# Two transformer blocks with differential, delta and stick-breaking attention and routed experts

A Trainium2 kernel in Tile, and a series of changes to it. Each change is traced through the code, then its result is given.

The kernel runs a first gated attention block, then `moe`, then `second_block`, on 512 tokens kept as four token tiles of 128 rows. In `moe`, `router` computes slot positions, and a loop over 16 pairs of experts gathers token rows, packs them by TensorE transposes, runs `experts` and adds the results to `x1` with `combine`. Inside `experts`, `mid` runs halfway through the first matmul group and dispatches later pairs, `fill` packs the next pair, and `late` adds the previous pair to token tile 0; the loop adds tiles 1 to 3 after `split_out`. PSUM is divided into four "acc" banks in `K.psd` and three "b" banks and one "ob" bank in `K.psb`. Semaphores and slot waits follow from the accesses in code order, and `issue_after` adds ordering on one engine only.

## The inputs

The reference program's inputs, by name, type and shape:

~~~text
x: float32 [1, 512, 1024]
norm1_g: float32 [1, 1024]
w_in: float32 [1, 1024, 5120]
v_norm_g: float32 [1, 8, 128]
w_s: float32 [1, 8, 128, 128]
b_s: float32 [1, 8, 128]
q_norm_g: float32 [1, 64]
k_norm_g: float32 [1, 64]
lambda_q1: float32 [1, 64]
lambda_k1: float32 [1, 64]
lambda_q2: float32 [1, 64]
lambda_k2: float32 [1, 64]
sub_norm_g: float32 [1, 128]
w_up_a: float32 [1, 1024, 1024]
w_up_b: float32 [1, 1024, 1024]
w_gate: float32 [1, 1024, 2048]
b_gate: float32 [1, 2048]
w_out: float32 [1, 1024, 1024]
norm2_g: float32 [1, 1024]
w_rg: float32 [1, 1024, 4]
b_rg: float32 [1, 4]
w_re: float32 [1, 1024, 32]
b_re: float32 [1, 32]
w1: float32 [1, 32, 1024, 256]
w3: float32 [1, 32, 1024, 256]
w2: float32 [1, 32, 256, 1024]
norm_gain_2: float32 [1, 1024]
w_in_2: float32 [1, 1024, 6152]
b_gate_2: float32 [1, 2048]
conv_w_2: float32 [1, 4, 1536]
a_log_2: float32 [1, 4]
dt_bias_2: float32 [1, 4]
dn_out_gain_2: float32 [1, 128]
sb_q_gain_2: float32 [1, 64]
sb_k_gain_2: float32 [1, 64]
w_up_a_2: float32 [1, 512, 1024]
w_up_b_2: float32 [1, 512, 1024]
w_out_2: float32 [1, 1024, 1024]
~~~

## The kernel

This version passes the check below. Parts that the changes do not touch are left out, as marked.

~~~python
import math
from contextlib import ExitStack, contextmanager, nullcontext
import concourse.bass as bass
import concourse.tile as tile
from concourse import mybir
from concourse._compat import with_exitstack
from concourse.masks import make_identity
F = mybir.dt.float32
R = mybir.dt.float32r
I32 = mybir.dt.int32
BF = mybir.dt.bfloat16
AF = mybir.ActivationFunctionType
OP = mybir.AluOpType
AX = mybir.AxisListType
PSUM = bass.MemoryType.PSUM
P = 128
EPS = 1e-6
NEG = -1.0e30
class Ctx:
    pass
@contextmanager
def prio(K, value):
    old = K.tc.cur_priority
    K.tc.cur_priority = value
    yield
    K.tc.cur_priority = old
def rsqrt_newton(K, out, src, scale, n, tag):
    eng = K.nc.vector
    v = K.sm.tile([P, n], F, name=f"rv_{tag}", tag=f"rv{tag}")
    y = K.sm.tile([P, n], F, name=f"ry_{tag}", tag=f"ry{tag}")
    t = K.sm.tile([P, n], F, name=f"rt_{tag}", tag=f"rt{tag}")
# ... lines 32 to 40 left out
def split_scaled(K, H, L, src, gain):
    K.nc.scalar.activation(H, src, AF.Copy, scale=gain)
    return K.nc.vector.scalar_tensor_tensor(L, src, gain, H.bitcast(F), op0=OP.mult, op1=OP.subtract)
def split_plain(K, H, L, src, eng=None):
    with K.tc.issue_after(K.h_after.ins) if K.h_after is not None else nullcontext():
        K.last_h = K.nc.scalar.copy(H, src)
    return (eng or K.nc.vector).tensor_sub(L, src, H.bitcast(F))
def load_w(K, W, n0, width, nk, name, hook=None):
    parts = []
    for q in range(0, nk, 4):
        raw = K.wp.tile([P, 4, width], F, name=f"raw_{name}_{q}", tag="raw", bufs=K.nraw)
        with K.tc.issue_after(K.load_after.ins) if K.load_after is not None else nullcontext():
            K.nc.sync.dma_start(raw, W[q * P:(q + 4) * P, n0:n0 + width].rearrange("(c p) n -> p c n", p=P))
        parts.append(raw)
        if q == 0 and hook is not None:
            hook()
    return parts
def dense(K, xs, W, n0, nk, evac, name, stationary="x", width=512, hook=None):
    nc = K.nc
    raws = load_w(K, W, n0, width, nk, name, hook)
    acc = [K.psd.tile([P, 512], F, name=f"acc_{name}_{t}", tag="acc") for t in range(4)]
    for k in range(0, nk, 2):
        wHL = K.wp.tile([P, 2, 2, width], R, name=f"wHL_{name}_{k}", tag="wHL", bufs=K.nwh)
        wH, wL = wHL[:, 0], wHL[:, 1]
        split_plain(K, wH, wL, raws[k // 4][:, k % 4:k % 4 + 2], nc.gpsimd if k // 2 in K.pool_split else None)
        for kk in range(2):
            d = k + kk
            H, L = xs(d)
# ... lines 69 to 81 left out
def transpose_x(K, x, rcol, gcol, hs, name):
    nc = K.nc
    src = [K.t8.tile([P, 4, 512], F, name=f"xn_{name}{n}", tag="t8") for n in range(2)]
# ... lines 85 to 87 left out
    for d in range(8):
        ps = K.psb.tile([P, 512], F, name=f"psT_{name}_{d}", tag="b", bufs=3)
        for t in range(4):
            nc.tensor.transpose(ps[:, t * P:t * P + P], src[d // 4][:, t, (d % 4) * P:(d % 4) * P + P], K.ident)
        H, L = hs(d)
        split_scaled(K, H, L, ps, gcol[:, d:d + 1])
def row_rms(K, src, out, name, both=False, big=None):
    nc = K.nc
    ss = K.sm.tile([P, 4, 2], F, name=f"ss_{name}", tag="ss")
    for t in range(4):
        for half in range(2):
            if big is not None:
                junk = big[:, t]
            else:
                junk = K.sp.tile([P, 512], F, name=f"junk_{name}_{half}_{t}", tag=("junk", "jo")[half if both else 0],
# ... lines 103 to 108 left out
    s1 = K.sm.tile([P, 4], F, name=f"s1_{name}", tag="s1")
    nc.vector.tensor_add(s1, ss[:, :, 0], ss[:, :, 1])
    rsqrt_newton(K, out, s1, 1.0 / 1024, 4, name)
def const_cols(K, I, name, entries, dma):
    nc = K.nc
    rows = K.cp.tile([P, P], F, name=f"crows_{name}", tag="crows")
    cols = K.cp.tile([P, P], F, name=f"ccols_{name}")
# ... lines 116 to 123 left out
    ps = K.psb.tile([P, P], F, name=f"ps_cc{name}", tag="b", bufs=3)
    nc.tensor.transpose(ps, rows, K.ident)
    nc.vector.tensor_copy(cols, ps)
def consts_early(K, I):
    K.ident = K.cp.tile([P, P], F, name="ident")
    make_identity(K.nc, K.ident)
    K.c_off = {}
    def colf(key, j=0, n=1):
        t, o = K.c_off[key]
        return t[:, o + j:o + j + n]
    K.cc = colf
    const_cols(K, I, "a", [("g1", I["norm1_g"][0].rearrange("(c p) -> c p", p=P))], K.nc.scalar)
def consts(K, I):
    nc = K.nc
    def seg(nm):
        return I[nm][0].rearrange("(c p) -> c p", p=P)
# ... lines 140 to 147 left out
def alibi(K):
    nc = K.nc
    base_i = K.sp.tile([P, 512], I32, name="base_i", tag="junk", bufs=2)
    nc.gpsimd.iota(base_i, [[1, 512]], base=-384, channel_multiplier=-1)
    base = K.cp.tile([P, 512], F, name="alibi")
    nc.gpsimd.tensor_copy(base, base_i)
    nc.gpsimd.affine_select(out=base, in_=base, pattern=[[-1, 512]], base=384, channel_multiplier=1,
                            compare_op=OP.is_ge, fill=NEG)
    return base
def neg_lambda(K, I):
    nc = K.nc
    lamv = K.sp.tile([P, 4, 64], F, name="lamv", tag="junk", bufs=2)
    for j, nm in enumerate(("lambda_q1", "lambda_k1", "lambda_q2", "lambda_k2")):
        nc.sync.dma_start(lamv[:, j], I[nm].to_broadcast((P, 64)))
    lp = K.sm.tile([P, 2, 64], F, name="lamp")
    nc.vector.tensor_mul(lp, lamv[:, 0::2], lamv[:, 1::2])
    ls = K.sm.tile([P, 2], F, name="lams")
    nc.vector.tensor_reduce(ls, lp, axis=AX.X, op=OP.add)
    nc.scalar.activation(ls, ls, AF.Exp)
    K.alog = K.cp.tile([P, 2, 4], F, name="alog")
# ... lines 168 to 170 left out
    nlam = K.sm.tile([P, 1], F, name="nlam")
    nc.vector.scalar_tensor_tensor(nlam, ls[:, 1:2], -0.2, ls[:, 0:1], op0=OP.add, op1=OP.subtract)
    return nlam
def first_attention(K, I, hs, filler):
# ... lines 175 to 177 left out
    def load_half(hh):
        tok = {}
        ssq = {}
        for nm, n0 in (("q", 2048), ("k", 3072)):
            T = K.t8.tile([P, 4, 512], F, name=f"{nm}tok{hh}", tag="t8")
            ss = K.sm.tile([P, 4, 8], F, name=f"ss{nm}{hh}")
            def ev(t, acc, T=T, ss=ss, nm=nm):
                nc.scalar.copy(T[:, t], acc)
                junk = K.sp.tile([P, 512], F, name=f"jk{nm}{hh}{t}", tag="junk", bufs=2)
                nc.scalar.activation(junk, acc, AF.Square)
                nc.vector.tensor_reduce(ss[:, t], junk.rearrange("p (g d) -> p g d", d=64), axis=AX.X, op=OP.add)
# ... lines 189 to 193 left out
            r = K.sm.tile([P, 32], F, name=f"r{nm}{hh}")
# ... lines 195 to 199 left out
        V = K.t8.tile([P, 4, 512], F, name=f"vtok{hh}", tag="t8")
        def evv(t, acc):
            if t % 2:
                nc.scalar.copy(V[:, t], acc)
            else:
                nc.vector.tensor_copy(V[:, t], acc)
        dense(K, hs, w_in, 4096 + 512 * hh, 8, evv, f"v{hh}")
        return tok["q"], tok["k"], V
    def scores(hh, j, Q, Kt):
        h = 4 * hh + j
        cs = slice(j * P, j * P + P)
        qk = K.t8r.tile([P, 4, 512], R, name=f"qkT{h}", tag="t8r")
        for i, (src, g) in enumerate(((Q, "gq"), (Kt, "gk"))):
            ps = K.psb.tile([P, 512], F, name=f"psqk{h}_{i}", tag="b", bufs=3)
# ... lines 214 to 216 left out
        bias = K.sp.tile([P, 512], F, name=f"bias{h}", tag="bias", bufs=2)
        nc.vector.tensor_scalar_mul(bias, base, 2.0 ** -(h + 1))
        s = K.sp.tile([P, 2, 1280], F, name=f"s{h}", tag="s", bufs=2)
        mx = K.sm.tile([P, 4, 2], F, name=f"mx{h}", tag="mx", bufs=2)
        sums = K.sm.tile([P, 2, 4], F, name=f"sums{h}", tag="sums", bufs=2)
        offs = [0, 128, 384, 768]
        for b in range(4):
            Ln = P * (b + 1)
            bs = slice(b * P, b * P + P)
            pss = [K.psb.tile([P, 512], F, name=f"pss{h}_{b}_{c}", tag="b", bufs=3) for c in range(2)]
# ... lines 227 to 239 left out
        rec = K.sm.tile([P, 2, 4], F, name=f"rec{h}", tag="rec", bufs=2)
        nc.vector.reciprocal(rec, sums)
        coef = K.sm.tile([P, 4], F, name=f"coef{h}", tag="coef", bufs=2)
        nc.vector.scalar_tensor_tensor(coef, sums[:, 0], K.nlam, rec[:, 1], op0=OP.mult, op1=OP.mult)
        return h, cs, s, rec, coef, offs
    def mix(st, V, O):
        h, cs, s, rec, coef, offs = st
        pso = K.psb.tile([P, 4, P], F, name=f"pso{h}", tag="ob", bufs=1)
        for b in range(4):
# ... lines 249 to 251 left out
            pst = K.psb.tile([P, 4, P], F, name=f"psaT{h}_{b}", tag="b", bufs=3)
            for kb in range(b + 1):
                nc.tensor.transpose(pst[:, kb], s[:, 0, offs[b] + kb * P:offs[b] + kb * P + P], K.ident)
            aT = K.sp.tile([P, 4, P], F, name=f"aT{h}_{b}", tag="aT", bufs=2)
# ... lines 256 to 262 left out
    def finish(hh, O):
        ss = K.sm.tile([P, 4, 4], F, name=f"sso{hh}")
        for t in range(4):
            junk = K.sp.tile([P, 512], F, name=f"jo{hh}{t}", tag="jo", bufs=1)
            nc.scalar.activation(junk, O[:, t], AF.Square)
            nc.vector.tensor_reduce(ss[:, t], junk.rearrange("p (g d) -> p g d", d=P), axis=AX.X, op=OP.add)
        r = K.sm.tile([P, 16], F, name=f"ro{hh}")
# ... lines 270 to 273 left out
    def yb_half(hh, O):
        H = K.t8.tile([P, 4, 512], R, name=f"ybH{hh}", tag="t8")
        L = K.t8.tile([P, 4, 512], R, name=f"ybL{hh}", tag="t8")
        for j in range(4):
            ps = K.psb.tile([P, 512], F, name=f"psyb{hh}{j}", tag="b", bufs=3)
            for t in range(4):
                nc.tensor.transpose(ps[:, t * P:t * P + P], O[:, t, j * P:j * P + P], K.ident)
            split_scaled(K, H[:, j], L[:, j], ps, K.cc("gsub"))
        return H, L
    halves = []
    tok = load_half(0)
    for hh in range(2):
# ... lines 286 to 288 left out
        if True:
            O = K.t8.tile([P, 4, 512], F, name=f"otok{hh}", tag="t8")
# ... lines 291 to 301 left out
def gate_values(K, I, hs):
    nc = K.nc
    Vs = []
    for n in range(2):
        V = K.t8.tile([P, 4, 512], F, name=f"va{n}", tag="t8")
        ss = K.sm.tile([P, 4, 4], F, name=f"ssva{n}")
        def ev(t, acc):
            nc.scalar.copy(V[:, t], acc)
            junk = K.sp.tile([P, 512], F, name=f"jva{n}{t}", tag="junk", bufs=2)
            nc.scalar.activation(junk, acc, AF.Square)
            nc.vector.tensor_reduce(ss[:, t], junk.rearrange("p (g d) -> p g d", d=P), axis=AX.X, op=OP.add)
        dense(K, hs, I["w_in"][0], 1024 + 512 * n, 8, ev, f"va{n}")
        r = K.sm.tile([P, 16], F, name=f"rva{n}")
# ... lines 315 to 320 left out
def gating(K, I, hs, Vs):
    nc = K.nc
    wb = K.t8r.tile([P, 2, 8, P], F, name="wsbs", tag="t8r")
    nc.gpsimd.dma_start(wb[:, 0], I["w_s"][0].rearrange("g t s -> t g s"))
    nc.gpsimd.dma_start(wb[:, 1], I["b_s"].to_broadcast((P, 8, P)))
    wsT = K.t8r.tile([P, 8, P], F, name="wsT", tag="t8r")
    for q in range(2):
        ps = K.psb.tile([P, 4, P], F, name=f"pswsT{q}", tag="b", bufs=3)
# ... lines 329 to 334 left out
    for n in range(2):
        z = K.sp.tile([P, 4, 512], F, name=f"z{n}", tag="s", bufs=2)
        for gg in range(4):
            g = 4 * n + gg
            ps = K.psb.tile([P, 4, P], F, name=f"psz{g}", tag="b", bufs=3)
# ... lines 340 to 344 left out
        H = K.t8.tile([P, 4, 512], R, name=f"yaH{n}", tag="t8")
        L = K.t8.tile([P, 4, 512], R, name=f"yaL{n}", tag="t8")
        def evu(t, acc):
            nc.vector.tensor_mul(z[:, t], acc, z[:, t])
            split_plain(K, H[:, t], L[:, t], z[:, t])
# ... lines 350 to 352 left out
def gate_unit(K, hs, Wg, g0, bkey, n, br, pool, tag):
    nc = K.nc
    g = pool.tile([P, 4, 512], F, name=f"g_{bkey}{br}{n}", tag=tag)
    def evg(t, acc):
        with after(K):
            nc.scalar.activation(g[:, t], acc, AF.Tanh, bias=K.cc(bkey, 8 * br + 4 * n + t), scale=0.5)
        nc.vector.tensor_scalar(g[:, t], g[:, t], 0.5, 0.5, op0=OP.mult, op1=OP.add)
    dense(K, hs, Wg, g0 + 1024 * br + 512 * n, 8, evg, f"g{bkey}{br}{n}", stationary="w")
    return g
def up_unit(K, ys, Wu, nk, g, m, bkey, n, br):
    nc = K.nc
    def evu(t, acc):
        if br == 0:
            nc.vector.tensor_mul(m[:, t], acc, g[:, t])
        else:
            nc.vector.tensor_mul(g[:, t], acc, g[:, t])
            nc.vector.tensor_add(m[:, t], m[:, t], g[:, t])
    dense(K, ys, Wu, 512 * n, nk, evu, f"up{bkey}{br}{n}", stationary="w")
def split_merged(K, ms, bkey):
    out = []
    for n in range(2):
        H = K.t8.tile([P, 4, 512], R, name=f"mH_{bkey}{n}", tag="t8")
        L = K.t8.tile([P, 4, 512], R, name=f"mL_{bkey}{n}", tag="t8")
        for t in range(0, 4, 2):
            split_plain(K, H[:, t:t + 2], L[:, t:t + 2], ms[n][:, t:t + 2])
        out.append((H, L))
    return out
def sel(pairs):
    return lambda d: (pairs[d // 4][0][:, d % 4], pairs[d // 4][1][:, d % 4])
def first_block(K, I, dbg):
# ... lines 383 to 385 left out
    for half in range(2):
        t = K.t8.tile([P, 4, 512], F, name=f"x{half}", tag="t8")
# ... lines 388 to 392 left out
    r = K.sm.tile([P, 4], F, name="r1")
    row_rms(K, xs, r, "n1", True)
    h = []
    for half in range(2):
        h.append((K.t8.tile([P, 4, 512], R, name=f"hH{half}", tag="t8"),
                  K.t8.tile([P, 4, 512], R, name=f"hL{half}", tag="t8")))
# ... lines 399 to 405 left out
    for n in range(2):
        m = K.sp.tile([P, 4, 512], F, name=f"m1{n}", tag="s", bufs=2)
# ... lines 408 to 413 left out
def out_and_logits(K, I, m, xr):
    nc = K.nc
    wr = K.cp.tile([P, 8, 36], F, name="wr")
    K.br = K.cp.tile([P, 36], F, name="br")
# ... lines 418 to 423 left out
    gg = K.t8r.tile([P, 2, 1024], F, name="g2b", tag="t8r")
    K.g2b = gg[:, 0]
    nc.scalar.dma_start(K.g2b, I["norm2_g"].to_broadcast((P, 1024)))
    G2 = K.t8r.tile([P, 2, 1024], F, name="G2", tag="t8r")
# ... lines 428 to 430 left out
    K.h2d = K.dp.tile([512, 1024], F, name="x1d")
    K.ss2 = K.sm.tile([P, 4, 2], F, name="ss_n2")
    K.pre = {}
    K.n_ring = 0
    def prefetch(k):
        K.pre[k] = pair_weights(K, I, k)
    x1, K.lgh = [], []
    for n in range(2):
        xo = K.t8.tile([P, 4, 512], F, name=f"x1_{n}", tag="t8")
        nc.gpsimd.dma_start(xo, xr[:, :, 512 * n:512 * n + 512])
        if m is not None:
            def ev(t, acc):
                nc.vector.tensor_add(xo[:, t], acc, xo[:, t])
# ... lines 444 to 448 left out
        xT = K.sp.tile([P, 4, 512], F, name=f"x1T{n}", tag="s", bufs=2)
        for d in range(4):
            ps = K.psb.tile([P, 512], F, name=f"psx1T{n}{d}", tag="b", bufs=3)
# ... lines 452 to 457 left out
        for t in range(4):
            junk = K.sp.tile([P, 512], F, name=f"jn2{n}{t}", tag="jo", bufs=1)
            nc.scalar.activation(junk, xo[:, t], AF.Square, accum_out=K.ss2[:, t, n:n + 1])
        if n:
            r2 = K.sm.tile([P, 4], F, name="r2")
            s2 = K.sm.tile([P, 4], F, name="s2_n2")
# ... lines 464 to 466 left out
        lgh = K.sm.tile([P, 4, 36], F, name=f"lgh{n}")
        psl = K.psb.tile([P, 4, 36], F, name=f"pslog{n}", tag="ob", bufs=1)
# ... lines 469 to 478 left out
        for q in range(0, 4, 2):
            xg = K.sp.tile([P, 2, 512], F, name=f"x1g{n}{q}", tag="aT", bufs=2)
# ... lines 481 to 484 left out
def router_consts(K):
    nc, V = K.nc, K.nc.vector
    it = K.sp.tile([P, 2, P], I32, name="it", tag="junk", bufs=2)
# ... lines 488 to 490 left out
    K.slot = K.cp.tile([P, P], F, name="slot")
    V.tensor_copy(K.slot, it[:, 0])
    K.pj = K.cp.tile([P, 9], F, name="pj")
    V.tensor_copy(K.pj, it[:, 1, 0:9])
    pf = K.pj[:, 0:1]
    K.mh = K.cp.tile([P, 2], F, name="mh")
    V.tensor_scalar(K.mh[:, 0:1], pf, 64.0, None, op0=OP.is_lt)
    V.tensor_scalar(K.mh[:, 1:2], pf, 64.0, None, op0=OP.is_ge)
    K.Cb = K.cp.tile([P, 4, 16, 11], BF, name="Cb")
# ... lines 500 to 502 left out
    K.ustr = K.cp.tile([P, 2, P], BF, name="ustr")
    V.tensor_sub(K.ustr[:, 0], K.uinc, K.ident)
    V.tensor_copy(K.ustr[:, 1], K.ones)
def router(K, hook):
    nc = K.nc
    r2 = K.r2
    scr = K.sp.tile([P, 2560], F, name="rscr", tag="s", bufs=2)
# ... lines 510 to 522 left out
    V = nc.vector
    def bc(a, shape):
        return a.to_broadcast((P,) + shape)
# ... lines 526 to 529 left out
    def first_max(src, n, mx, oh, fi):
        g = src.shape[2]
        V.tensor_reduce(mx, src, axis=AX.X, op=OP.max)
        V.tensor_tensor(oh, src, bc(mx.unsqueeze(3), (4, g, n)), op=OP.is_equal)
        V.tensor_mul(oh, oh, bc(jf[:, :n].unsqueeze(1).unsqueeze(1), (4, g, n)))
        V.tensor_reduce(fi, oh, axis=AX.X, op=OP.min)
        V.tensor_tensor(oh, oh, bc(fi.unsqueeze(3), (4, g, n)), op=OP.is_equal)
# ... lines 537 to 541 left out
    le2 = tmp(4, 4, 8)
    V.scalar_tensor_tensor(le2, oh1, NEG, le, op0=OP.mult, op1=OP.add)
    first_max(lgg, 4, gm, ohg, tmp(4, 1))
    first_max(le2, 8, m2, oh2, tmp(4, 4))
# ... lines 546 to 549 left out
    M = K.sm.tile([P, 4, 32], BF, name="Mcount")
# ... lines 551 to 553 left out
    psp = K.psb.tile([P, 5, 32], F, name="pspos", tag="b", bufs=3)
# ... lines 555 to 559 left out
    K.posm = K.cp.tile([P, 4, 32], F, name="posm")
    big = tmp(4, 32)
    V.tensor_scalar(big.rearrange("p t e -> p (t e)"), Mv, -1.0e6, 1.0e6, op0=OP.mult, op1=OP.add)
    V.tensor_add(K.posm, big, psp[:, 0:4])
    def parts(src, out, n, eng):
        for i in range(3):
            eng.tensor_copy(out(i), src if n is None else bc(src.unsqueeze(2), (4, n)))
            if i < 2:
                eng.tensor_sub(src, src, out(i) if n is None else out(i)[:, :, 0])
    rp = tmp(4)
    nc.gpsimd.tensor_copy(rp, r2)
    parts(rp, lambda i: K.Cb[:, :, :, 2 + i], 16, nc.gpsimd)
    hook()
    K.gi = K.cp.tile([P, 16], I32, name="gi")
    K.rs = K.cp.tile([P, 16], F, name="rslot")
    K.cs = K.cp.tile([P, 16], F, name="cslot")
    def dispatch(k0, nk, first, weights):
        ps = K.psb.tile([P, nk, 10], F, name=f"psdisp{k0}_{first:d}", tag="b", bufs=3)
        ks = slice(k0, k0 + nk)
        for k in range(k0, k0 + nk):
            dispatch_mm(K, ps[:, k - k0], one_hot(K, k), K.Cb[:, :, k], first, weights)
        last = None
        if first:
            last = slot_index(K, ps, K.gi[:, ks], K.rs[:, ks])
        if weights:
            w = K.sm.tile([P, nk, 2], F, name=f"sw{k0}")
            V.tensor_reduce(w, ps[:, :, 4:10].rearrange("p k (j i) -> p k j i", i=3), axis=AX.X, op=OP.add)
            V.tensor_scalar(w[:, :, 0], w[:, :, 0], K.mh[:, 0:1], None, op0=OP.mult)
            V.scalar_tensor_tensor(K.cs[:, ks], w[:, :, 1], K.mh[:, 1:2], w[:, :, 0], op0=OP.mult, op1=OP.add)
        return last
    K.dispatch = dispatch
    for k in range(2):
        done = dispatch(k, 1, True, False).ins
        gather_rows(K, K.Gs[k], K.gi[:, k:k + 1])
    mxc = tmp(1)
    with K.tc.issue_after(done):
        V.tensor_reduce(mxc, psp[:, 4], axis=AX.X, op=OP.max)
    K.mxi = K.cp.tile([P, 1], I32, name="mxi")
    V.tensor_copy(K.mxi, mxc)
    K.ce = K.cp.tile([P, 4, 32], F, name="ce")
# ... lines 600 to 624 left out
def one_hot(K, k):
    D = K.sp.tile([P, 4, 2, 64], BF, name=f"D{k}", tag="junk", bufs=2)
    K.nc.vector.tensor_tensor(D, K.posm[:, :, 2 * k:2 * k + 2].unsqueeze(3).to_broadcast((P, 4, 2, 64)),
                              K.slot[:, 0:64].unsqueeze(1).unsqueeze(1).to_broadcast((P, 4, 2, 64)), op=OP.is_equal)
    return D
def dispatch_mm(K, out, D, C, first, weights):
    def mm(cols, Ct, t, start, stop):
        K.nc.tensor.matmul(cols, D[:, t].rearrange("p a b -> p (a b)"), Ct, start=start, stop=stop)
    lo, hi = (1 if first else 4), (10 if weights else 4)
    if first:
        for t in range(4):
            for i in range(2):
                mm(out[:, 0:1], C[:, t, i:i + 1], t, t + i == 0, t + i == 4)
    for t in range(4):
        mm(out[:, lo:hi], C[:, t, lo + 1:hi + 1], t, t == 0, t == 3)
def slot_index(K, ps, gi, rs):
    V = K.nc.vector
    last = V.tensor_scalar(gi, ps[:, :, 0], 4096.0, None, op0=OP.add)
    V.tensor_reduce(rs, ps[:, :, 1:4], axis=AX.X, op=OP.add)
    return last
def load_w13(K, I, e, q, t, dyn=False):
    for j, w in enumerate(("w1", "w3")):
        src = I[w][0][bass.ds(e, 1)].rearrange("o a b -> (o a) b") if dyn else I[w][0][e]
        K.nc.sync.dma_start(t[:, j], src[512 * q:512 * q + 512, :].rearrange("(p c) n -> p c n", p=P))
def load_w2(K, I, e, t, dyn=False):
    src = I["w2"][0][bass.ds(e, 1)].rearrange("o a b -> (o a) b") if dyn else I["w2"][0][e]
    K.nc.sync.dma_start(t, src.rearrange("(p c) n -> p c n", p=P))
RING = ("t8",) * 10 + ("raw", "raw", "wHL", "wHL")
def pair_weights(K, I, k):
    def tile(shape, nm):
        tag = RING[K.n_ring % len(RING)] if k < 14 else "t8"
        K.n_ring += 1
        pool, bufs = (K.t8, None) if tag == "t8" else (K.wp, K.nraw if tag == "raw" else K.nwh)
        return pool.tile(shape, F, name=f"{nm}_{k}", tag=tag, bufs=bufs)
# ... lines 659 to 668 left out
def gather_rows(K, G, idx):
    K.nc.gpsimd.indirect_dma_start(out=G, out_offset=None, in_=K.h2d[:, :],
                                   in_offset=bass.IndirectOffsetOnAxis(ap=idx, axis=0),
                                   bounds_check=511, oob_is_err=False)
def pack_rows(K, G, nm):
    nc = K.nc
    S = K.sp.tile([P, 8, P], F, name=f"S{nm}", tag="aT", bufs=2)
    for q in range(2):
        ps = K.psb.tile([P, 4, P], F, name=f"psG{nm}{q}", tag="b", bufs=3)
        for d in range(4):
            nc.tensor.transpose(ps[:, d], G[:, 512 * q + d:512 * q + 512:4], K.ident)
        (nc.vector.tensor_copy if q else nc.scalar.copy)(S[:, 4 * q:4 * q + 4], ps)
    return S
def pair_mm(K, out, lhsT, rhs, start, stop):
    for j in range(2):
        js = slice(64 * j, 64 * j + 64)
        with K.tc.issue_after(K.mm_last.ins) if K.mm_last is not None else nullcontext():
            K.mm_last = K.nc.tensor.matmul(out[js], lhsT[:, js], rhs(j), start=start, stop=stop, tile_position=(0, 64 * j))
def experts(K, S, w, rs, nm, mid=None, fill=None, late=None):
    nc = K.nc
    w13, w2 = w
    K.mm_last = None
    acc = K.psd.tile([P, 512], F, name=f"acc_e{nm}", tag="acc")
    for d in range(8):
        pair_mm(K, acc, S[:, d], lambda j: w13[j, d // 4][:, :, d % 4], d == 0, d == 7)
        if d == 3 and mid is not None:
            with K.tc.issue_after(K.mm_last.ins):
                mid()
    pre = K.sp.tile([P, 512], F, name=f"pre{nm}", tag="bias", bufs=2)
    nc.scalar.activation(pre, acc, AF.Copy, scale=rs)
    if fill is not None:
        with K.tc.issue_after(K.mm_last.ins):
            fill()
    pm = K.psb.tile([P, 4, P], F, name=f"pm{nm}", tag="b", bufs=3)
    for f in range(4):
        tp = nc.tensor.transpose(pm[:, f], pre[:, 256 * (f // 2) + f % 2:256 * (f // 2) + 256:2], K.ident)
    th = K.sp.tile([P, 2, P], F, name=f"th{nm}", tag="th", bufs=2)
    nc.scalar.activation(th, pm[:, 0:2], AF.Tanh, scale=0.5)
    nc.vector.scalar_tensor_tensor(th, th, 1.0, pm[:, 0:2], op0=OP.add, op1=OP.mult)
    gated = nc.vector.scalar_tensor_tensor(th, th, 0.5, pm[:, 2:4], op0=OP.mult, op1=OP.mult)
    if late is not None:
        with K.tc.issue_after(tp.ins), K.tc.issue_after(gated.ins):
            late()
    po = [K.psd.tile([P, 512], F, name=f"po{nm}_{n}", tag="acc") for n in range(2)]
    for n in range(2):
        for f in range(2):
            pair_mm(K, po[n], th[:, f], lambda j: w2[j][:, f, 512 * n:512 * n + 512], f == 0, f == 1)
    return po
def slot_map(K, D, nm):
    nc = K.nc
    ps = K.psb.tile([P, 512], BF, name=f"psD{nm}", tag="b", bufs=3)
    for t in range(4):
        nc.tensor.transpose(ps[:, t * P:t * P + P], D[:, t].rearrange("p a b -> p (a b)"), K.negm[:, 0])
    DT = K.sp.tile([P, 512], R, name=f"DT{nm}", tag=("jo", "DT")[K.n_dt % 2], bufs=1)
    K.n_dt += 1
    nc.scalar.copy(DT, ps)
    return DT
def split_out(K, po, cs, nm):
    Y = K.sp.tile([P, 2, 2, 512], R, name=f"Y{nm}", tag="s", bufs=2)
    for n in range(2):
        split_scaled(K, Y[:, 0, n], Y[:, 1, n], po[n], cs)
    return Y[:, 0], Y[:, 1]
def combine(K, H, L, DT, x, nm, out=None, ts=range(4)):
    nc = K.nc
    out = x if out is None else out
    for t in ts:
        for n in range(2):
            acc = K.psd.tile([P, 512], F, name=f"psc{nm}{t}{n}", tag="acc")
            nc.tensor.matmul(acc, DT[:, t * P:t * P + P], H[:, n], start=True, stop=False)
            nc.tensor.matmul(acc, DT[:, t * P:t * P + P], L[:, n], start=False, stop=True)
            nc.vector.tensor_add(out[n][:, t], x[n][:, t], acc)
def moe(K, I, x1):
    nc, tc = K.nc, K.tc
    pre = K.pre
    K.n_dt = 0
    router(K, lambda: None)
    if 1 not in pre:
        pre[1] = pair_weights(K, I, 1)
    K.weights()
    overflow(K, I, K.Gs[2], x1, 3, pre[1])
    Ss, DTs, Ys = {}, {}, {}
    def pack(k):
        Ss[k] = pack_rows(K, K.Gs[k % 3], str(k))
        if 0 < k < 13:
            gather_rows(K, K.Gs[k % 3], K.gi[:, k + 3:k + 4])
    pack(0)
    for k in range(16):
        for j in (k, k + 1, k + 2):
            if j < 16 and j not in pre:
                pre[j] = pair_weights(K, I, j)
        def mid():
            if k == 0:
                K.dispatch(2, 3, True, True)
                for g in (2, 3):
                    gather_rows(K, K.Gs[g % 3], K.gi[:, g:g + 1])
                K.dispatch(0, 2, False, True)
            elif k < 12:
                K.dispatch(k + 4, 1, True, True)
            DTs[k] = slot_map(K, one_hot(K, k), f"{k}")
        def fill():
            if k < 15:
                pack(k + 1)
        def late():
            if k:
                combine(K, *Ys[k - 1], DTs[k - 1], x1, f"{k - 1}", ts=range(1))
        po = experts(K, Ss[k], pre[k], K.rs[:, k:k + 1], f"{k}", mid, fill, late)
        Ys[k] = split_out(K, po, K.cs[:, k:k + 1], f"{k}")
        if k:
            combine(K, *Ys[k - 1], DTs[k - 1], x1, f"{k - 1}", ts=range(1, 4))
    x2 = [K.t8.tile([P, 4, 512], F, name=f"x2_{n}", tag="t8") for n in range(2)]
    combine(K, *Ys[15], DTs[15], x1, "15", x2)
    return x2
def overflow(K, I, G, x1, held, w):
    nc, tc = K.nc, K.tc
    V = nc.vector
    w13, w2 = w
    pd = K.dp.tile([32, P, 4, 2], F, name="posd")
    rv = nc.values_load(K.mxi[0:1, 0:1], min_val=0, max_val=512)
    with tc.If(rv > 64):
        both = K.sp.tile([P, 32, 4, 2], F, name="posb", tag="ovf", bufs=1)
# ... lines 789 to 791 left out
        roff = K.cp.tile([P, 1], F, name="roff")
        V.memset(roff, -64.0)
        with tc.For_i(0, 4) as r:
            with tc.For_i(0, 32) as e:
                pe = K.sp.tile([P, 4, 2], F, name="pe", tag="ovp", bufs=1)
                nc.sync.dma_start(pe, pd[bass.ds(e, 1)].rearrange("o p t i -> (o p) t i"))
                V.tensor_scalar(pe[:, :, 0], pe[:, :, 0], roff, None, op0=OP.add)
                C = K.sp.tile([P, 4, 11], BF, name="ovC", tag="ovC", bufs=1)
# ... lines 800 to 804 left out
                D = K.sp.tile([P, 4, 2, 64], BF, name="ovD", tag="junk", bufs=2)
                V.tensor_tensor(D.rearrange("p t a b -> p t (a b)"), pe[:, :, 0:1].to_broadcast((P, 4, P)),
                                K.slot.unsqueeze(1).to_broadcast((P, 4, P)), op=OP.is_equal)
                ps = K.psb.tile([P, 1, 10], F, name="ovps", tag="b", bufs=3)
                dispatch_mm(K, ps[:, 0], D, C, True, True)
                gi = K.sm.tile([P, 1], I32, name="ovgi")
                rs = K.sm.tile([P, 1], F, name="ovrs")
                slot_index(K, ps, gi, rs)
                cs = K.sm.tile([P, 1], F, name="ovcs")
                V.tensor_reduce(cs, ps[:, 0, 4:7], axis=AX.X, op=OP.add)
                gather_rows(K, G, gi)
                S = pack_rows(K, G, "ov")
                for q in range(2):
                    load_w13(K, I, e, q, w13[1, q], dyn=True)
                load_w2(K, I, e, w2[1], dyn=True)
                po = experts(K, S, ({(j, q): w13[1, q] for j in range(2) for q in range(2)}, [w2[1], w2[1]]), rs, "ov")
                DT = slot_map(K, D, "ov")
                H, L = split_out(K, po, cs, "ov")
                combine(K, H, L, DT, x1, "ov")
            V.tensor_scalar(roff, roff, -128.0, None, op0=OP.add)
        for q in range(2):
            load_w13(K, I, held, q, w13[1, q])
        load_w2(K, I, held, w2[1])
def consts2(K):
    nc = K.nc
    c = K.cp
    K.ones = c.tile([P, P], F, name="ones")
    nc.gpsimd.memset(K.ones, 1.0)
    K.uinc = c.tile([P, P], F, name="uinc")
    nc.gpsimd.affine_select(out=K.uinc, in_=K.ones, pattern=[[1, P]], base=0, channel_multiplier=-1,
                            compare_op=OP.is_ge, fill=0.0)
    up = K.sp.tile([P, P], F, name="upper", tag="junk", bufs=2)
    nc.vector.tensor_sub(up, K.uinc, K.ident)
    K.negm = c.tile([P, 2, P], BF, name="negm")
    nc.vector.tensor_copy(K.negm[:, 0], K.ident)
    nc.vector.tensor_scalar(K.negm[:, 1], up, -NEG, NEG, op0=OP.mult, op1=OP.add)
    xi = K.sp.tile([P, 2, P], I32, name="xi", tag="jo", bufs=1)
    nc.gpsimd.iota(xi[:, 0], [[1, P]], base=0, channel_multiplier=0)
    nc.gpsimd.iota(xi[:, 1], [[0, P]], base=0, channel_multiplier=1)
    nc.vector.tensor_tensor(xi[:, 0], xi[:, 0], xi[:, 1], op=OP.bitwise_xor)
    xf = K.sp.tile([P, P], F, name="xf", tag="bias", bufs=2)
    nc.vector.tensor_copy(xf, xi[:, 0])
    lm = [K.sp.tile([P, 4, P], F, name=f"lm{i}", tag="aT", bufs=2) for i in range(2)]
    lm = [lm[lb // 4][:, lb % 4] for lb in range(6)]
    for lb in range(6):
        nc.vector.scalar_tensor_tensor(lm[lb], xf, float(2 ** lb), up, op0=OP.is_ge, op1=OP.mult)
    for lb in range(5):
        nc.vector.tensor_sub(lm[lb], lm[lb], lm[lb + 1])
    K.mask0 = c.tile([P, 2, P], F, name="mask0")
    K.maskl = c.tile([P, 4, P // 2], F, name="maskl")
    nc.vector.tensor_copy(K.mask0[:, 0], lm[0])
    for l0, n in ((0, 4), (4, 1)):
        ps = K.psb.tile([P, n, P], F, name=f"ps_lm{l0}", tag="b", bufs=3)
        for i in range(n):
            nc.tensor.transpose(ps[:, i], lm[l0 + i], K.ident)
        for i in range(n):
            lb = l0 + i
# ... lines 862 to 866 left out
    K.ntri = c.tile([P, 2, P], R, name="ntri")
    low = K.sp.tile([P, 2, P], F, name="low", tag="junk", bufs=2)
    nc.vector.tensor_scalar(low[:, 0], K.uinc, 1.0, -1.0, op0=OP.mult, op1=OP.add)
    nc.vector.tensor_scalar(low[:, 1], K.ones, -1.0, None, op0=OP.mult)
    nc.vector.tensor_copy(K.ntri, low)
def bcast3(a, n):
    return a.unsqueeze(2).to_broadcast((P, a.shape[1], n))
def delta_inputs(K, I, hs, W):
    nc = K.nc
    tok = {}
    ss = K.sm.tile([P, 2, 4, 4], F, name="ssqk")
    for ti, nm in enumerate(("k", "q", "v")):
        col0 = {"q": 0, "k": 512, "v": 1024}[nm]
        U = K.sp.tile([P, 4, 515], F, name=f"U{nm}", tag="s", bufs=2)
        nc.gpsimd.memset(U[:, :, 0:3], 0.0)
        T = K.t8.tile([P, 4, 512], F, name=f"tok2{nm}", tag="t8")
        def ev(h, acc, nm=nm, U=U, T=T, col0=col0, ti=ti):
            j0 = col0 // P + h
            y = K.sp.tile([P, 512], F, name=f"cv{nm}{h}", tag="cv", bufs=2)
            th = K.sp.tile([P, 512], F, name=f"cth{nm}{h}", tag="cth", bufs=2)
            nc.scalar.activation(y, acc, AF.Copy, scale=K.cc("cw", 36 + j0))
            nc.scalar.copy(U[:, h, 3:515], acc)
            for j in range(3):
                nc.vector.scalar_tensor_tensor(y, U[:, h, j:j + 512], K.cc("cw", 12 * j + j0), y, op0=OP.mult, op1=OP.add)
            nc.scalar.activation(th, y, AF.Tanh, scale=0.5)
            nc.vector.scalar_tensor_tensor(y, th, 1.0, y, op0=OP.add, op1=OP.mult)
            ps = K.psb.tile([P, 4, P], F, name=f"psc{nm}{h}", tag="b", bufs=3)
            for t in range(4):
                nc.tensor.transpose(ps[:, t], y[:, t * P:t * P + P], K.ident)
            dst = T[:, :, h * P:h * P + P]
            if nm == "v":
                nc.scalar.activation(dst, ps, AF.Copy, scale=0.5)
            else:
                nc.scalar.copy(dst, ps)
                nc.scalar.activation(th.rearrange("p (t d) -> p t d", d=P), ps, AF.Square)
                nc.vector.tensor_reduce(ss[:, ti, :, h], th.rearrange("p (t d) -> p t d", d=P), axis=AX.X, op=OP.add)
        K.pool_split = (0, 1) if nm == "k" else (1, 3)
        dense(K, hs, W, col0, 8, ev, f"a{nm}", stationary="w")
        tok[nm] = T
    r = K.sm.tile([P, 2, 16], F, name="rqk")
# ... lines 907 to 910 left out
def delta_gates(K, I, BA):
    nc = K.nc
    al = K.alog
    beta = K.sm.tile([P, 4, 4], F, name="beta")
    nc.scalar.activation(beta, BA[:, :, 0:4], AF.Tanh, scale=0.5)
    nc.vector.tensor_scalar(beta, beta, 0.5, 0.5, op0=OP.mult, op1=OP.add)
    a = K.sm.tile([P, 4, 4], F, name="adt")
    nc.vector.tensor_add(a, BA[:, :, 4:8], al[:, 1:2].to_broadcast((P, 4, 4)))
    l = K.sm.tile([P, 4, 4], F, name="lsp")
# ... lines 920 to 922 left out
    g = K.sm.tile([P, 4, 4], F, name="gdel")
    nc.vector.scalar_tensor_tensor(g, a, 0.0, l, op0=OP.max, op1=OP.add)
    nc.vector.scalar_tensor_tensor(g, g, -1.0, al[:, 0:1].to_broadcast((P, 4, 4)), op0=OP.mult, op1=OP.mult)
    gf = g.rearrange("p t h -> p (t h)")
    ps = K.psb.tile([P, 2, 16], F, name="psgc", tag="b", bufs=3)
    nc.tensor.matmul(ps[:, 0], K.uinc, gf, start=True, stop=True)
    nc.tensor.matmul(ps[:, 1], K.ones, gf, start=True, stop=True)
    gc = K.sm.tile([P, 2, 16], F, name="gc")
    nc.vector.tensor_copy(gc, ps)
    ex = K.sm.tile([P, 3, 16], F, name="gex")
# ... lines 933 to 935 left out
    be = K.sm.tile([P, 16], F, name="bexp")
    nc.vector.tensor_mul(be, beta.rearrange("p t h -> p (t h)"), ex[:, 0])
    return beta.rearrange("p t h -> p (t h)"), g, gc, ex, be
def delta_prep(K, t, tok, r, dg, qT, kqT):
# ... lines 940 to 942 left out
    def v4(a):
        return a[:, t].rearrange("p (h d) -> p h d", d=P)
# ... lines 945 to 948 left out
    kT = K.sp.tile([P, 4, P], F, name=f"kT{t}", tag="kT", bufs=2)
    for src, dst in ((kn, kT), (qn, qT[:, t])):
        ps = K.psb.tile([P, 4, P], F, name=f"pskT{t}", tag="b", bufs=3)
        for h in range(4):
            nc.tensor.transpose(ps[:, h], src[:, h], K.ident)
        nc.scalar.copy(dst, ps)
    kbe = K.sp.tile([P, 4, P], F, name=f"kbe{t}", tag="kbe", bufs=2)
    nc.vector.tensor_mul(kbe, kn, bcast3(be[:, s4], P))
    psG = K.psb.tile([P, 4, P], F, name=f"psG{t}", tag="b", bufs=3)
    for h in range(4):
        nc.tensor.matmul(psG[:, h], g[:, t, h:h + 1].to_broadcast((P, P)), K.uinc, start=True, stop=True)
    DL = K.sp.tile([P, 4, P], F, name=f"DL{t}", tag="cv", bufs=2)
    DU = K.sp.tile([P, 4, P], F, name=f"DU{t}", tag="cth", bufs=2)
# ... lines 962 to 966 left out
    nc.gpsimd.affine_select(out=DL, in_=DL, pattern=[[0, 4], [-1, P]], base=0, channel_multiplier=1,
                            compare_op=OP.is_gt, fill=0.0)
    nc.gpsimd.affine_select(out=DU, in_=DU, pattern=[[0, 4], [1, P]], base=0, channel_multiplier=-1,
                            compare_op=OP.is_ge, fill=0.0)
    pk = K.psb.tile([P, 4, P], F, name=f"pskk{t}", tag="b", bufs=3)
    for h in range(4):
        nc.tensor.matmul(pk[:, h], kT[:, h], kT[:, h], start=True, stop=True)
    pq = K.psb.tile([P, 4, P], F, name=f"pskq{t}", tag="b", bufs=3)
    for h in range(4):
        nc.tensor.matmul(pq[:, h], kT[:, h], qT[:, t, h], start=True, stop=True)
    W5 = K.sp.tile([P, 5, 4, P], F, name=f"W5{t}", tag="s", bufs=2)
# ... lines 978 to 982 left out
    pm = K.psb.tile([P, 4, P], F, name=f"psMT{t}", tag="b", bufs=3)
# ... lines 984 to 986 left out
    def mb(i):
        return K.mask0[:, i:i + 1].to_broadcast((P, 4, P))
# ... lines 989 to 994 left out
def half_blocks(a, lb, odd):
    return a.rearrange("p h (n o b) -> p h n o b", o=2, b=2 ** lb)[:, :, :, odd]
def delta_level(K, sts, lb):
    nc = K.nc
    def out(st, nm, tag="b", bufs=3):
        ps = K.psb.tile([P, 4, P // 2], F, name=f"ps{nm}{st['t']}_{lb}", tag=tag, bufs=bufs)
        return ps.rearrange("p h (n b) -> p h n b", b=2 ** lb)
# ... lines 1002 to 1022 left out
def delta_corner(K, sts, b):
    nc = K.nc
    pairs = [(slice(k, k + b), slice(k + b, k + 2 * b)) for k in range(0, P, 2 * b)]
    def out(st, nm, tag="b", bufs=3):
        return K.psb.tile([P, 4, b], F, name=f"ps{nm}{st['t']}c{b}", tag=tag, bufs=bufs)
    def mm(ps, lhsT, rhs, rows, lo, cols):
        for h in range(4):
            nc.tensor.matmul(ps[lo, h], lhsT[rows, h, lo], rhs[rows, h, cols], start=True, stop=True,
                             tile_position=(rows.start, lo.start))
# ... lines 1032 to 1053 left out
def delta_apply(K, st, wT):
# ... lines 1055 to 1057 left out
    pu = K.psb.tile([P, 4, P], F, name=f"psu{t}", tag="b", bufs=3)
# ... lines 1059 to 1061 left out
    pw = K.psb.tile([P, 4, P], F, name=f"psw{t}", tag="b", bufs=3)
# ... lines 1063 to 1066 left out
def delta_scan(K, tok, dg, qT, wT, kqT, O):
    nc = K.nc
    ex = dg[3]
    S = None
    for t in range(4):
# ... lines 1072 to 1074 left out
        if t:
            pw = K.psb.tile([P, 4, P], F, name=f"psws{t}", tag="b", bufs=3)
# ... lines 1077 to 1079 left out
            pq = K.psb.tile([P, 4, P], F, name=f"psqs{t}", tag="b", bufs=3)
# ... lines 1081 to 1084 left out
        po = K.psb.tile([P, 4, P], F, name=f"pso2{t}", tag="b", bufs=3)
# ... lines 1086 to 1091 left out
        if t < 3:
            pS = K.psb.tile([P, 4, P], F, name=f"psS{t}", tag="b", bufs=3)
            for h in range(4):
                nc.tensor.matmul(pS[:, h], kd[:, h], u[:, h], start=True, stop=True)
            Sn = K.sp.tile([P, 4, P], F, name=f"S2{t}", tag="kT", bufs=2)
# ... lines 1097 to 1102 left out
            S = Sn
def after(K):
    return K.tc.issue_after(K.act_mark.ins) if K.act_mark is not None else nullcontext()
OFFS = [0, 512, 896, 1152, 1280]
GROUPS = [(0, 1), (1, 2), (2, 4)]
def stick_qk(K, c2, Q, Kt):
    nc = K.nc
    qk = K.t8r.tile([P, 4, 512], R, name=f"qkbT{c2}", tag="t8r")
    for i, (src, gk) in enumerate(((Q, "gsq"), (Kt, "gsk"))):
        ps = K.psb.tile([P, 512], F, name=f"psqkb{c2}_{i}", tag="b", bufs=3)
        for t in range(4):
            nc.tensor.transpose(ps[:, t * P:t * P + P], src[:, t, c2 * P:c2 * P + P], K.ident)
        split_scaled(K, qk[:, 2 * i], qk[:, 2 * i + 1], ps, K.cc(gk))
    return qk
def stick_keep(K, h, qk):
# ... lines 1118 to 1120 left out
    HL = K.sp.tile([P, 2, 1280], R, name=f"spHL{h}", tag="s", bufs=2)
    LS = K.sp.tile([P, 1280], F, name=f"LS{h}", tag="kbe", bufs=2)
    for i, (k0, k1) in enumerate(GROUPS):
        o = slice(OFFS[k0], OFFS[k1])
        n = OFFS[k1] - OFFS[k0]
        pz = K.psb.tile([P, 512], F, name=f"psz{h}_{k0}", tag="b", bufs=3)
# ... lines 1127 to 1134 left out
        l = K.sp.tile([P, 512], F, name=f"l{h}_{k0}", tag=("cv", "junk")[(3 * h + i) % 2], bufs=2)[:, :n]
        sp = K.sp.tile([P, 512], F, name=f"sp{h}_{k0}", tag=("cth", "kT")[(3 * h + i) % 2], bufs=2)[:, :n]
# ... lines 1137 to 1147 left out
def stick_mix(K, h, st, po, V):
    nc = K.nc
    HL, LS = st
    hh = h % 2
    for k0, k1 in GROUPS:
        o = slice(OFFS[k0], OFFS[k1])
        pr = K.psb.tile([P, 512], F, name=f"psr{h}_{k0}", tag="b", bufs=3)
# ... lines 1155 to 1169 left out
def stick(K, Q, Kt, V, zb):
    qks = {0: stick_qk(K, 0, Q, Kt)}
    st = stick_keep(K, 0, qks[0])
    for h in range(8):
# ... lines 1174 to 1179 left out
        if h % 2 == 0:
            po = K.psb.tile([P, 512], F, name=f"psob{h}", tag="ob", bufs=1)
# ... lines 1182 to 1184 left out
def second_block(K, I, x2, x2d):
    nc = K.nc
    W = I["w_in_2"][0]
    r3 = K.sm.tile([P, 4], F, name="r3")
    row_rms(K, x2, r3, "n3", big=K.t8.tile([P, 4, 512], F, name="sqjunk", tag="t8"))
# ... lines 1190 to 1193 left out
    for half in range(2):
        h.append((K.t8.tile([P, 4, 512], R, name=f"h3H{half}", tag="t8"),
                  K.t8.tile([P, 4, 512], R, name=f"h3L{half}", tag="t8")))
# ... lines 1197 to 1200 left out
    BA = K.sm.tile([P, 4, 8], F, name="BA")
    bt = {}
    ssb = K.sm.tile([P, 2, 4, 8], F, name="ssb")
    def sq(i, t, src):
        junk = K.sp.tile([P, 512], F, name=f"jb{i}{t}", tag="junk", bufs=2)
        nc.scalar.activation(junk, src, AF.Square)
        nc.vector.tensor_reduce(ssb[:, i, t], junk.rearrange("p (g d) -> p g d", d=64), axis=AX.X, op=OP.add)
    Q = K.t8.tile([P, 4, 512], F, name="qbtok", tag="t8")
    def evA(t, acc):
        nc.vector.tensor_copy(BA[:, t], acc[:, 0:8])
        nc.scalar.copy(Q[:, t, 0:252], acc[:, 8:260])
    def evB(t, acc):
        nc.scalar.copy(Q[:, t, 252:512], acc[:, 0:260])
        sq(0, t, Q[:, t])
# ... lines 1215 to 1217 left out
    qT = K.t8.tile([P, 4, 4, P], F, name="qT2", tag="t8")
    wT, kqT = (K.t8r.tile([P, 4, 4, P], F, name=nm, tag="t8r") for nm in ("wT2", "kqT2"))
    p0 = K.tc.cur_priority
    K.tc.cur_priority = p0 + 10000
    Kt = K.t8.tile([P, 4, 512], F, name="kbtok", tag="t8")
    def evK(t, acc):
        nc.scalar.copy(Kt[:, t], acc)
        sq(1, t, acc)
    dense(K, hs, W, 2568, 8, evK, "kb")
    V = K.t8.tile([P, 4, 512], F, name="vbtok", tag="t8")
    dense(K, hs, W, 3080, 8, lambda t, acc: nc.scalar.copy(V[:, t], acc), "vb")
    rb = K.sm.tile([P, 2, 32], F, name="rb2")
# ... lines 1230 to 1234 left out
    def raw_unit(n0, nm):
        Z = K.t8.tile([P, 4, 512], F, name=nm, tag="t8")
        def ev(t, acc):
            if t % 2:
                nc.scalar.copy(Z[:, t], acc)
            else:
                nc.vector.tensor_copy(Z[:, t], acc)
        dense(K, hs, W, n0, 8, ev, nm, stationary="w")
        return Z
    def silu2_unit(n0, nm):
        z = K.t8.tile([P, 4, 512], F, name=nm, tag="t8")
        def evz(t, acc):
            th = K.sp.tile([P, 512], F, name=f"t{nm}{t}", tag="junk", bufs=2)
            K.tanh_last = nc.scalar.activation(th, acc, AF.Tanh, scale=0.5)
            nc.vector.scalar_tensor_tensor(z[:, t], th, 1.0, acc, op0=OP.add, op1=OP.mult)
        dense(K, hs, W, n0, 8, evz, nm, stationary="w")
        return z
    za = silu2_unit(1536, "za")
    with prio(K, p0):
# ... lines 1254 to 1261 left out
        O = tok["q"]
        delta_scan(K, tok, dg, qT, wT, kqT, O)
        sso = K.sm.tile([P, 16], F, name="sso2")
        for t in range(4):
            junk = K.sp.tile([P, 512], F, name=f"jo2{t}", tag="kT", bufs=2)
            nc.scalar.activation(junk, O[:, t], AF.Square)
            nc.vector.tensor_reduce(sso[:, 4 * t:4 * t + 4], junk.rearrange("p (g d) -> p g d", d=P), axis=AX.X, op=OP.add)
        ro = K.sm.tile([P, 16], F, name="ro2")
# ... lines 1270 to 1273 left out
        for hd in range(4):
            ps = K.psb.tile([P, 512], F, name=f"psoa{hd}", tag="b", bufs=3)
# ... lines 1276 to 1294 left out
    for nm, z in (("oa", za), ("ob", zb)):
        H = K.t8.tile([P, 4, 512], R, name=f"{nm}H", tag="t8")
        L = K.t8.tile([P, 4, 512], R, name=f"{nm}L", tag="t8")
# ... lines 1298 to 1301 left out
    for n in range(2):
        m = K.sp.tile([P, 4, 512], F, name=f"m2{n}", tag="s", bufs=2)
# ... lines 1304 to 1308 left out
    for n in range(2):
        xo = K.t8.tile([P, 4, 512], F, name=f"xo{n}", tag="t8")
        nc.gpsimd.dma_start(xo, x2d.rearrange("(t p) d -> p t d", p=P)[:, :, 512 * n:512 * n + 512])
        def ev(t, acc):
            nc.vector.tensor_add(xo[:, t], acc, xo[:, t])
# ... lines 1314 to 1317 left out
def body(ctx: ExitStack, tc, I, O, dbg=None):
    K = Ctx()
# ... lines 1320 to 1324 left out
    K.cp = ctx.enter_context(tc.tile_pool(name="cp", bufs=1))
    K.wp = ctx.enter_context(tc.tile_pool(name="wp", bufs=2))
    K.t8 = ctx.enter_context(tc.tile_pool(name="t8", bufs=12))
    K.t8r = ctx.enter_context(tc.tile_pool(name="t8r", bufs=2))
    K.psd = ctx.enter_context(tc.tile_pool(name="psd", bufs=4, space=PSUM))
    K.psb = ctx.enter_context(tc.tile_pool(name="psb", bufs=3, space=PSUM))
    K.dp = ctx.enter_context(tc.tile_pool(name="dp", bufs=1, space=bass.MemoryType.DRAM))
    def tok(ap):
        return ap.rearrange("(t p) d -> p t d", p=P)
    def load(name):
        xs = []
        for n in range(2):
            xo = K.t8.tile([P, 4, 512], F, name=f"ld{n}", tag="t8")
            nc.sync.dma_start(xo, tok(I[name])[:, :, 512 * n:512 * n + 512])
            xs.append(xo)
        return xs
    def store(dst, x):
        for n in range(2):
            nc.sync.dma_start(tok(dst)[:, :, 512 * n:512 * n + 512], x[n])
    with ExitStack() as s1:
        K.sm = s1.enter_context(tc.tile_pool(name="sm", bufs=1))
        K.sp = s1.enter_context(tc.tile_pool(name="sp", bufs=2))
# ... lines 1347 to 1359 left out
    K.sm = ctx.enter_context(tc.tile_pool(name="sm2", bufs=1))
    K.sp = ctx.enter_context(tc.tile_pool(name="sp2", bufs=2))
    x2d = K.dp.tile([512, 1024], F, name="x2d")
    x = second_block(K, I, x, x2d)
    store(O, x)
_INS = ["x", "norm1_g", "w_in", "v_norm_g", "w_s", "b_s", "q_norm_g", "k_norm_g", "lambda_q1", "lambda_k1",
# ... lines 1366 to 1368 left out
def kernel(**inputs):
# ... lines 1370 to 1374 left out
    for name in _INS:
        a = np.ascontiguousarray(inputs[name])
        arrays[f"in_{name}"] = a
        aps[name] = nc.dram_tensor(f"in_{name}", a.shape, mybir.dt.from_np(a.dtype), kind="ExternalInput").ap()
    out = nc.dram_tensor("out_0", (1, 512, 1024), F, kind="ExternalOutput").ap()
# ... lines 1380 to 1384 left out
~~~

## The check

Each version is built for the chip and then run in the instruction-level simulator with its race detector on. The run must end, and the outputs must be finite and agree with the reference within bounds. A version can fail by a data race (a PSUM bank conflict among them), a semaphore race, a deadlock, NaN or inf, wrong values, a read of memory that it has not written, or a refusal by the build. The simulator fills memory that was never written with NaN and refuses most reads of bytes that still belong to an earlier tile. Tile gives a tile its slot at its first write; tiles of one tag take their slots in the order in which the code first writes them, while other ready work may be reordered; a deadlock over slots is found when the kernel is built.

## Change 1, to the kernel above

~~~diff
--- before.py
+++ after.py
@@ -684,16 +684,13 @@
         js = slice(64 * j, 64 * j + 64)
         with K.tc.issue_after(K.mm_last.ins) if K.mm_last is not None else nullcontext():
             K.mm_last = K.nc.tensor.matmul(out[js], lhsT[:, js], rhs(j), start=start, stop=stop, tile_position=(0, 64 * j))
-def experts(K, S, w, rs, nm, mid=None, fill=None, late=None):
+def experts(K, S, w, rs, nm, mid=None, fill=None):
     nc = K.nc
     w13, w2 = w
     K.mm_last = None
     acc = K.psd.tile([P, 512], F, name=f"acc_e{nm}", tag="acc")
     for d in range(8):
         pair_mm(K, acc, S[:, d], lambda j: w13[j, d // 4][:, :, d % 4], d == 0, d == 7)
-        if d == 3 and mid is not None:
-            with K.tc.issue_after(K.mm_last.ins):
-                mid()
     pre = K.sp.tile([P, 512], F, name=f"pre{nm}", tag="bias", bufs=2)
     nc.scalar.activation(pre, acc, AF.Copy, scale=rs)
     if fill is not None:
@@ -706,9 +703,9 @@
     nc.scalar.activation(th, pm[:, 0:2], AF.Tanh, scale=0.5)
     nc.vector.scalar_tensor_tensor(th, th, 1.0, pm[:, 0:2], op0=OP.add, op1=OP.mult)
     gated = nc.vector.scalar_tensor_tensor(th, th, 0.5, pm[:, 2:4], op0=OP.mult, op1=OP.mult)
-    if late is not None:
+    if mid is not None:
         with K.tc.issue_after(tp.ins), K.tc.issue_after(gated.ins):
-            late()
+            mid()
     po = [K.psd.tile([P, 512], F, name=f"po{nm}_{n}", tag="acc") for n in range(2)]
     for n in range(2):
         for f in range(2):
@@ -764,14 +761,13 @@
                 K.dispatch(0, 2, False, True)
             elif k < 12:
                 K.dispatch(k + 4, 1, True, True)
+            if k:
+                combine(K, *Ys[k - 1], DTs[k - 1], x1, f"{k - 1}", ts=range(1))
             DTs[k] = slot_map(K, one_hot(K, k), f"{k}")
         def fill():
             if k < 15:
                 pack(k + 1)
-        def late():
-            if k:
-                combine(K, *Ys[k - 1], DTs[k - 1], x1, f"{k - 1}", ts=range(1))
-        po = experts(K, Ss[k], pre[k], K.rs[:, k:k + 1], f"{k}", mid, fill, late)
+        po = experts(K, Ss[k], pre[k], K.rs[:, k:k + 1], f"{k}", mid, fill)
         Ys[k] = split_out(K, po, K.cs[:, k:k + 1], f"{k}")
         if k:
             combine(K, *Ys[k - 1], DTs[k - 1], x1, f"{k - 1}", ts=range(1, 4))
~~~

The change moves the `mid` call in `experts` from the middle of the first matmul group to after `gated`, behind `fill`, and folds the `late` work into `mid`. Two things are to be checked: whether every column of `K.gi` that `gather_rows` reads in `pack` has been written by an earlier `dispatch`, and whether `combine` still adds each pair to token tile 0 exactly once.

In the changed `experts`, `fill()` stands before `mid()`. At k = 0 `fill` calls `pack(1)`, whose test `0 < k < 13` holds, so `gather_rows(K, K.Gs[k % 3], K.gi[:, k + 3:k + 4])` reads column 4 of `K.gi`. In `router`, the loop `for k in range(2):` dispatches columns 0 and 1. Columns 2 to 4 come from `K.dispatch(2, 3, True, True)`, which sits in `mid` of k = 0 and now follows the gather.

Dependencies are taken from accesses in code order, so the gather has no writer of column 4 to wait for; `slot_index` is instead ordered behind that read. `indirect_dma_start` takes its row indices from bytes never written. The check counts that as a failure: a read of memory that the version has not written. The same inversion stands for k = 1 to 11, where `pack(k + 1)` reads column k + 4 ahead of its dispatch.

For token tile 0, `mid` adds pair k - 1 with `ts=range(1)`, `late` is gone, and the later call covers `range(1, 4)`. Each pair is added once there, but the read at k = 0 already breaks the run.

Verdict: it reads memory that it has not written, or goes out of bounds.

Result: the version read memory that it had not written, or went out of bounds.

~~~text
RuntimeError: Attempt to read data for sbuf tensor gi_4300 (id: 413) accessed memory that's uninitialized
~~~

## Change 2, to the kernel above

~~~diff
--- before.py
+++ after.py
@@ -768,13 +768,10 @@
         def fill():
             if k < 15:
                 pack(k + 1)
-        def late():
-            if k:
-                combine(K, *Ys[k - 1], DTs[k - 1], x1, f"{k - 1}", ts=range(1))
-        po = experts(K, Ss[k], pre[k], K.rs[:, k:k + 1], f"{k}", mid, fill, late)
+        po = experts(K, Ss[k], pre[k], K.rs[:, k:k + 1], f"{k}", mid, fill)
         Ys[k] = split_out(K, po, K.cs[:, k:k + 1], f"{k}")
         if k:
-            combine(K, *Ys[k - 1], DTs[k - 1], x1, f"{k - 1}", ts=range(1, 4))
+            combine(K, *Ys[k - 1], DTs[k - 1], x1, f"{k - 1}")
     x2 = [K.t8.tile([P, 4, 512], F, name=f"x2_{n}", tag="t8") for n in range(2)]
     combine(K, *Ys[15], DTs[15], x1, "15", x2)
     return x2
~~~

The change removes `late` from `moe` and lets one `combine` call after `split_out` handle all token tiles of pair `k - 1`. Two things are to be checked: whether `Ys[k - 1]` and `DTs[k - 1]` keep their slots until that `combine` has read them, and whether each of the four token tiles of `x1` receives each pair exactly once.

`split_out` takes `Y` from tag "s" with `bufs=2`. At the `combine` of iteration k, `Ys[k - 1]` and `Ys[k]` fill both slots, and the next first write of that tag in the loop is `Y` of k + 1, traced after this `combine`. `slot_map` alternates the tags "jo" and "DT" through `K.n_dt % 2`, one slot each. `DTs[k]` therefore lies in the other tag, and `DTs[k + 1]`, which reuses the slot of `DTs[k - 1]`, is first written in `mid` of k + 1. Both new writers wait for the release that follows the `combine` matmuls, and those matmuls need neither of them. Both operands keep their slots. The "acc" tiles come free as well: each is read last by the activation into `pre`, by `split_scaled` or by the add in `combine`, and none of these waits for a later "acc" tile.

`experts` is now called without `late`, so `late` is `None` and its block emits nothing. The single call in the loop uses the default `ts=range(4)`. For k from 1 to 15 it adds pairs 0 to 14 to tiles 0, 1, 2 and 3. Then `combine(K, *Ys[15], DTs[15], x1, "15", x2)` adds pair 15 while writing `x2`. Every token tile receives 16 pairs, each exactly once.

Verdict: it passes the check.

Result: the version passed the check.

## Change 3, to the kernel above

~~~diff
--- before.py
+++ after.py
@@ -705,10 +705,7 @@
     th = K.sp.tile([P, 2, P], F, name=f"th{nm}", tag="th", bufs=2)
     nc.scalar.activation(th, pm[:, 0:2], AF.Tanh, scale=0.5)
     nc.vector.scalar_tensor_tensor(th, th, 1.0, pm[:, 0:2], op0=OP.add, op1=OP.mult)
-    gated = nc.vector.scalar_tensor_tensor(th, th, 0.5, pm[:, 2:4], op0=OP.mult, op1=OP.mult)
-    if late is not None:
-        with K.tc.issue_after(tp.ins), K.tc.issue_after(gated.ins):
-            late()
+    nc.vector.scalar_tensor_tensor(th, th, 0.5, pm[:, 2:4], op0=OP.mult, op1=OP.mult)
     po = [K.psd.tile([P, 512], F, name=f"po{nm}_{n}", tag="acc") for n in range(2)]
     for n in range(2):
         for f in range(2):
~~~

The change deletes from `experts` the block that calls `late`, while `moe` still passes `late` and still calls `combine` with `range(1, 4)`. Two things are to be checked: whether the `po` tiles can take their "acc" slots in the new order of first writes, and whether token tile 0 of `x1` receives the contribution of every pair.

Per iteration the "acc" tag is now first written by `acc_e`, then the two `po` tiles, then the six tiles of the `combine` with `range(1, 4)`, over the four slots of `K.psd`. `acc_e` is read last by the activation into `pre`, which precedes the `po` matmuls. The earlier `combine` tiles are read last by `nc.vector.tensor_add(out[n][:, t], x[n][:, t], acc)`, which needs no `po` of this iteration. The `po` tiles of the previous iteration are read last by `split_scaled`, which needs no `po` of this iteration either; every slot that `po` can wait for is freed by work that does not wait for `po`, and the slots hold.

`moe` still defines `late` and passes it, and the signature of `experts` still accepts it, but no line of the body calls it any more. That function held the only call in the loop with `ts=range(1)`. The remaining call after `split_out` covers tiles 1 to 3. For k from 1 to 15, pairs 0 to 14 reach three token tiles and never tile 0. Of the `combine` calls in `moe` itself that still run, only `combine(K, *Ys[15], DTs[15], x1, "15", x2)` touches tile 0, with pair 15. Its 128 rows in `x2` miss 15 of 16 pairs.

Verdict: it gives wrong values.

Result: the version gave wrong values.

~~~text
output 0 (1, 512, 1024): relative error 1.219e-01 (under 2e-2 is asked for); farthest at (0, 120, 375): 22.22974967956543 for 75.5244369506836
~~~
